# A change to a kernel

A Trainium2 kernel in Tile for eight cores. Each change is traced through the code before it is run; then its result is given, and at the end why.

## The inputs

From the reference program:

~~~python
D_MODEL = 1024
BATCH = 1
SEQ = 256
DEPTH = 2
MEM_LEN = 256
EPS = 1e-6
MIX_WIDTH = D_MODEL
GROUP_WIDTH = MIX_WIDTH // 4
GLA_HEADS = 4
GLA_DV = GROUP_WIDTH // GLA_HEADS
GLA_DK = GLA_DV // 2
GLA_RANK = 16
GLA_TAU = 16.0
GLA_CHUNK = 64
POOL_WINDOWS = (2, 4, 8, 16)
POOL_GROUPS = len(POOL_WINDOWS)
POOL_CG = GROUP_WIDTH // POOL_GROUPS
DSA_HEADS = 4
DSA_DH = GROUP_WIDTH // DSA_HEADS
IDX_HEADS = 8
IDX_DIM = 32
DSA_TOPK_MAX = 256
DSA_QBLOCK = 128
SGU_GROUPS = 4
SGU_CHUNK = 128
SGU_CG = GROUP_WIDTH // SGU_GROUPS
REL_BUCKETS = 32
REL_MAX_DIST = 128
XA_HEADS = 4
XA_DH = 64
D_FF = 2816
N_EXPERTS = 8
TOP_K = 2
D_FF_EXPERT = 3584
IN_SPLITS = (
    GLA_HEADS * GLA_DK, GLA_HEADS * GLA_DK, GROUP_WIDTH, GROUP_WIDTH, GLA_RANK,
    GROUP_WIDTH,
    GROUP_WIDTH, GROUP_WIDTH, GROUP_WIDTH, IDX_HEADS * IDX_DIM, IDX_DIM, IDX_HEADS,
    2 * GROUP_WIDTH,
)
IN_WIDTH = sum(IN_SPLITS)
kernel_name = 'hybrid_parallel_group_block'
F32 = jnp.float32
~~~

The reference program's inputs, by name, type and shape, before any split over the cores:

~~~text
x: bfloat16 [1, 256, 1024]
mem: bfloat16 [1, 256, 1024]
rel_bias: bfloat16 [32, 4]
final_norm: bfloat16 [1024]
norm_mix: bfloat16 [2, 1024]
w_in: bfloat16 [2, 1024, 2616]
gla_wa2: bfloat16 [2, 16, 128]
gla_ba: bfloat16 [2, 128]
gla_norm: bfloat16 [2, 256]
pool_w: bfloat16 [2, 4, 64, 64]
pool_b: bfloat16 [2, 4, 64]
pool_scale: bfloat16 [2, 256]
sgu_ln_g: bfloat16 [2, 256]
sgu_ln_b: bfloat16 [2, 256]
sgu_w: bfloat16 [2, 4, 128, 128]
sgu_b: bfloat16 [2, 4, 128]
w_out: bfloat16 [2, 1024, 1024]
norm_xa: bfloat16 [2, 1024]
norm_mem: bfloat16 [2, 1024]
xa_wq: bfloat16 [2, 1024, 256]
xa_wkv: bfloat16 [2, 1024, 512]
xa_wo: bfloat16 [2, 256, 1024]
norm_ffn: bfloat16 [2, 1024]
ffn_w1: bfloat16 [1, 1024, 2816]
ffn_w3: bfloat16 [1, 1024, 2816]
ffn_w2: bfloat16 [1, 2816, 1024]
router: bfloat16 [1, 1024, 8]
moe_w1: bfloat16 [1, 8, 1024, 3584]
moe_w3: bfloat16 [1, 8, 1024, 3584]
moe_w2: bfloat16 [1, 8, 3584, 1024]
~~~

## The kernel

This version passes the check below. Parts that the changes do not touch are left out, as marked.

~~~python
import math
import numpy as np
import ml_dtypes
import concourse.bass as bass
from concourse import mybir
from concourse.kernels.custom_comms.mesh import (
    tile_mesh_allgather_device,
    tile_mesh_alltoall_device,
    tile_mesh_reducescatter_device,
)
G8 = [list(range(8))]
BF = mybir.dt.bfloat16
F16 = mybir.dt.float16
F32 = mybir.dt.float32
AF = mybir.ActivationFunctionType
OP = mybir.AluOpType
AX = mybir.AxisListType
EPS = 1e-6
NEG = -1e30
CAP = 128
ALL8 = ("core_a", "core_b", "hbm")
G4 = ("core_b", "hbm")
# ... lines 23 to 45 left out
def _rel_bucket_onehot():
    d = 255 - np.arange(512)
    n = np.maximum(d, 0)
    nf = np.maximum(n, 1).astype(np.float32)
    large = 16 + (np.log(nf / np.float32(16)) / np.float32(math.log(8.0)) * np.float32(16)).astype(np.int32)
    large = np.minimum(large, 31)
    b = np.where(n < 16, n, large)
    oh = np.zeros((33, 512), np.float32)
    vis = d >= 0
    oh[b[vis], np.arange(512)[vis]] = 8.0
    oh[32, ~vis] = -240000.0
    return oh
def _pool_band():
    out = np.zeros((8, 128, 2, 128), np.float32)
    for pid in range(8):
        hf, g = pid // 4, pid % 4
        win = (2, 4, 8, 16)[g]
        for i in range(128):
            t = hf * 128 + i
            cnt = min(t + 1, win)
            for s in range(max(0, t - win + 1), t + 1):
                out[pid, s % 128, int(s // 128 != hf), i] += 1.0 / cnt
            out[pid, i, 0, i] -= 1.0
    return out.reshape(8, 128, 256)
def kernel(tc, ins, outs):
    nc = tc.nc
    bfn = ml_dtypes.bfloat16
    ar = np.arange(128)
    ident = np.eye(128, dtype=np.float32)
    anti = np.fliplr(ident).copy()
    blk = ((ar[:, None] // 64 == ar[None, :] // 64) & (ar[:, None] <= ar[None, :])).astype(np.float32)
    triu = (ar[:, None] <= ar[None, :]).astype(np.float32)
# ... lines 78 to 83 left out
    iota1 = np.tile(np.arange(1, 257, dtype=np.float32), (128, 1))
# ... lines 85 to 94 left out
    bias_dram = nc.dram_tensor("bias_scratch", [512], BF)
    pools = []
    def mkpool(**kw):
        p = tc.tile_pool(**kw)
        pools.append(p)
        return p.__enter__()
    cp = mkpool(name="cp", bufs=1)
    wp = mkpool(name="wp", bufs=1)
    ap = mkpool(name="ap", bufs=1)
    pp = mkpool(name="pp", bufs=6, space=bass.MemoryType.PSUM)
    pq = mkpool(name="pq", bufs=2, space=bass.MemoryType.PSUM)
    side = [False]
    def ps(name="ps", dt=F32, cols=512, parts=128):
        return (pq if side[0] else pp).tile([128, 512 if dt == F32 else 1024], dt, name=name, tag="c" if side[0] else "b")
    pid_s = nc.sync.partition_id()
# ... lines 110 to 115 left out
    TABLE = (AF.Exp, AF.Ln, AF.Gelu_apprx_tanh, AF.Tanh, AF.Silu)
    def nosync(frm, to):
        tc.add_manual_dep(frm.ins, to.ins.name, mybir.DependencyInfo(mybir.DependencyClass.NoSync, mybir.DependencyReason.DATA), reason="order")
    def act_set(name):
        i = nc.scalar.preload_act_table_set(name)
        for o in seg["ops"]:
            nosync(i, o)
        seg["ops"] = []
        seg["load"] = i
    act_set("natural_log_exp_and_others")
    xt = ap.tile([32, 1024], BF, name="xt", tag="t2a")
    nc.sync.dma_start(out=xt[:], in_=ins["x"][0])
    cbt = cp.tile([128, 768], BF, name="cbt")
    nc.scalar.dma_start(out=cbt[:, 0:128], in_=c_bf[:, 0:128])
    grow0 = cp.tile([16, 128], BF, name="grow0")
    nc.sync.dma_start(out=grow0[:], in_=ins["norm_mix"].rearrange("l (k p) -> (l k) p", p=128))
    mt = ap.tile([32, 1024], BF, name="mt", tag="t2b")
    nc.scalar.dma_start(out=mt[:], in_=ins["mem"][0])
    grow = cp.tile([56, 128], BF, name="grow")
    for i, nm in enumerate(("norm_mem", "norm_xa", "norm_ffn")):
        nc.scalar.dma_start(out=grow[16 * i : 16 * i + 16, :], in_=ins[nm].rearrange("l (k p) -> (l k) p", p=128))
    nc.scalar.dma_start(out=grow[48:56, :], in_=ins["final_norm"].rearrange("(k p) -> k p", p=128))
    I_b, J_b, BLK, TRIU, STRI, ONE = (cbt[:, i * 128 : (i + 1) * 128] for i in range(6))
    epsc = cp.tile([128, 1], F32, name="epsc")
    nc.vector.memset(epsc[:], EPS)
    ONEc = cp.tile([128, 1], F32, name="onec")
    nc.vector.memset(ONEc[:], 1.0)
    ones_h = cp.tile([128, 128], F16, name="ones_h")
    nc.vector.memset(ones_h[:], 1.0)
    gT0 = cp.tile([128, 16], BF, name="gT0")
    gT = cp.tile([128, 56], BF, name="gT")
# ... lines 147 to 149 left out
    def bc(a, shape):
        return a.to_broadcast(shape)
    def pace(d, after):
        for i in after if isinstance(after, (list, tuple)) else (after,):
            if i is not None:
                tc.add_manual_dep(d.ins, i.ins.name, mybir.DependencyInfo(mybir.DependencyClass.Sync, mybir.DependencyReason.DATA), reason="pace")
    OFF = dict(aq=0, ak=128, av=256, ag=512, lr=768, bu=784, cq=1040, ck=1296, cv=1552, qi=1808, ki=2064, wi=2096, du=2104, dv=2360)
    WIN = 1256
    def load_win(l, first=None, rest=None):
        w = wp.tile([128, 8, WIN], BF, name=f"win{l}", tag="win")
        src = ins["w_in"][l]
        def ld(c0, start, n, after=None):
            v = src[:, start : start + n] if isinstance(start, int) else src[:, bass.ds(start, n)]
            i = nc.sync.dma_start(out=w[:, :, c0 : c0 + n], in_=v.rearrange("(k p) c -> p k c", p=128))
            if after is not None:
                pace(i, after)
        ld(512, OFF["qi"], 296, first)
        ld(808, OFF["dv"], 256, first)
        nc.vector.tensor_copy(w[:, :, 128:256].rearrange("p k (j c) -> p k j c", j=4), bc(w[:, :, 768:800].unsqueeze(2), [128, 8, 4, 32]))
        r = rest() if callable(rest) else rest
        ld(64, g_s * 64 + OFF["ck"], 64, first)
        ld(0, g_s * 32 + OFF["ak"], 32, first)
        ld(32, OFF["lr"], 32, first)
        ld(256, g_s * 32 + OFF["aq"], 64, first)
        ld(320, g_s * 64 + OFF["cq"], 64, first)
        ld(1064, g_s * 64 + OFF["av"], 64, r)
        ld(1128, g_s * 64 + OFF["cv"], 64, r)
        ld(1192, g_s * 64 + OFF["bu"], 64, r)
        ld(384, g_s * 64 + OFF["ag"], 64, r)
        ld(448, g_s * 64 + OFF["du"], 64, r)
        return w
    def load_wout(l, after=None):
        w = wp.tile([128, 4, 2, 1024], BF, name=f"wout{l}", tag="wout")
        src = ins["w_out"][l].rearrange("(m h g p) c -> h m p g c", m=2, h=2, g=4, p=64)
        for m in range(2):
            for h in range(2):
                pace(nc.sync.dma_start(out=w[64 * h : 64 * h + 64, :, m, :], in_=src[h, m]), after)
        return w
    def load_xw(l, after=None):
        w = wp.tile([128, 4096], BF, name=f"xw{l}", tag="xw")
        wq = w[:, 0:2048].rearrange("p (k c) -> p k c", k=8)
        wo = w[:, 2048:4096].rearrange("p (k c) -> p k c", k=2)
        pace(nc.sync.dma_start(out=wq, in_=ins["xa_wq"][l].rearrange("(k p) c -> p k c", p=128)), after)
        pace(nc.sync.dma_start(out=wo, in_=ins["xa_wo"][l].rearrange("(k p) c -> p k c", p=128)), after)
        return wq, wo
    hT = cp.tile([128, 8, 32], F32, name="hT")
    def act(out, in_, f, bias=None, scale=None, **kw):
        i = act_raw(out, in_, f, bias, scale, **kw)
        if f in TABLE:
            nosync(i, seg["load"])
            seg["ops"].append(i)
        return i
    def act_raw(out, in_, f, bias=None, scale=None, **kw):
        a = dict(kw)
        if bias is not None:
            a["bias"] = bias
        if scale is not None:
            a["scale"] = scale
        return nc.scalar.activation(out, in_, f, **a)
    def warm(src, n):
        o = side[0]
        side[0] = True
        p = ps("warm")
        side[0] = o
        v = src[:].rearrange("p k t -> p (k t)")
        for _ in range(n):
            nc.tensor.matmul(p[:, 0:256], ones_h[:], v, start=True, stop=True)
    done = {}
    def rms(src, gain, name, out_dt=F16):
        sq = ap.tile([128, 8, 32], F16, name="rms_sq", bufs=2)
        act(sq[:], src[:], AF.Square)
        p = ps("rms_ps")
        for k in range(8):
            nc.tensor.matmul(p[:, 0:32], ones_h[:], sq[:, k, :], start=k == 0, stop=k == 7)
        warm(sq, 4)
        hg = src
        if gain is not None:
            hg = ap.tile([128, 8, 32], F32, name="rms_hg", tag="rms_hg", bufs=2)
            nc.vector.tensor_tensor(out=hg[:], in0=src[:], in1=bc(gain.unsqueeze(2), [128, 8, 32]), op=OP.mult)
        ln = ap.tile([128, 32], F32, name="rms_ln", bufs=2)
        act(ln[:], p[:, 0:32], AF.Ln, bias=epsc[:], scale=1.0 / 1024)
        act(ln[:], ln[:], AF.Exp, scale=-0.5)
        o = ap.tile([128, 8, 32], out_dt, name=name, bufs=1)
        done["rms"] = nc.vector.tensor_tensor(out=o[:], in0=hg[:], in1=bc(ln[:].unsqueeze(1), [128, 8, 32]), op=OP.mult)
        return o
    def tin(src, dst):
        p = ps("tin", BF)
        for k in range(8):
            nc.tensor.transpose(p[:, 32 * k : 32 * k + 32], src[:, 128 * k : 128 * k + 128], I_b[0:32, 0:32])
        nc.vector.tensor_copy(dst[:].rearrange("p k t -> p (k t)"), p[:, 0:256])
    def gather_hn(hn, name):
        o = ap.tile([128, 8, 8, 32], F16, name="hn_all", tag="hn_all", bufs=1)
        tile_mesh_allgather_device(tc, o[:].rearrange("p r k t -> p r (k t)"), hn[:].rearrange("p k t -> p (k t)"), "R p f -> S p R f", replica_groups=G8)
        return o
# ... lines 244 to 249 left out
    hn_all = gather_hn(hn, "mix0")
    warm(hn, 8)
    side[0] = True
# ... lines 253 to 255 left out
    mT = ap.tile([128, 8, 32], F32, name="mT")
    tin(mt, mT)
    mn = rms(mT, None, "mn")
    mn_all = ap.tile([128, 8, 8, 32], F16, name="mn_all", tag="part")
    tile_mesh_allgather_device(tc, mn_all[:].rearrange("p r k t -> p r (k t)"), mn[:].rearrange("p k t -> p (k t)"), "R p f -> S p R f", replica_groups=G8)
    side[0] = False
    nc.sync.dma_start(out=cbt[:, 128:768], in_=c_bf[:, 128:768])
    SMASKt = cp.tile([128, 256], F32, name="SMASKt")
    nc.gpsimd.memset(SMASKt[:], 1.0)
    nc.gpsimd.memset(SMASKt[:].rearrange("p (c i) -> p c i", i=64)[:, :, 0:1], 0.0)
    SMASK = SMASKt[:]
    IOTAt = cp.tile([128, 256], F32, name="IOTAt")
    nc.gpsimd.iota(IOTAt[:], [[1, 256]], base=1, channel_multiplier=0, allow_small_or_imprecise_dtypes=True)
    IOTA1 = IOTAt[:]
    I_h = cp.tile([128, 128], F16, name="I_h")
    nc.gpsimd.tensor_copy(I_h[:], I_b)
    hft = cp.tile([128, 258], F32, name="hft")
    nc.sync.dma_start(out=hft[:], in_=c_hf[bass.ds(hf_s, 1), :, :].rearrange("o p c -> p (o c)"))
    CAUS, HF, NHF = hft[:, 0:256], hft[:, 256:257], hft[:, 257:258]
    band = cp.tile([128, 2, 128], BF, name="band")
    nc.sync.dma_start(out=band[:], in_=c_band[bass.ds(pid_s, 1), :, :].rearrange("o p (a t) -> p (o a) t", a=2))
    oh = cp.tile([33, 512], BF, name="oh")
    nc.sync.dma_start(out=oh[:], in_=c_oh[:, :])
    rb = cp.tile([33, 1], BF, name="rb")
    nc.vector.memset(rb[:], 1.0)
    nc.sync.dma_start(out=rb[0:32, :], in_=ins["rel_bias"][:, :])
    wa2 = cp.tile([128, 2, 32], BF, name="wa2")
    nc.sync.dma_start(out=wa2[32:48, :, :], in_=ins["gla_wa2"].rearrange("l r c -> r l c"))
    prm = cp.tile([128, 16], BF, name="prm")
# ... lines 285 to 290 left out
    prf = cp.tile([128, 16], F32, name="prf")
    nc.gpsimd.tensor_copy(prf[:], prm[:])
    plw = cp.tile([64, 2, 64], BF, name="plw")
    nc.sync.dma_start(out=plw[:], in_=ins["pool_w"].rearrange("l o c d -> c (l o) d"))
    lng = cp.tile([128, 2, 64], BF, name="lng")
    lnb = cp.tile([128, 2, 64], BF, name="lnb")
    nc.sync.dma_start(out=lng[:], in_=ins["sgu_ln_g"].rearrange("l c -> (l c)").partition_broadcast(128).rearrange("p (l c) -> p l c", l=2))
    nc.sync.dma_start(out=lnb[:], in_=ins["sgu_ln_b"].rearrange("l c -> (l c)").partition_broadcast(128).rearrange("p (l c) -> p l c", l=2))
    sgw = cp.tile([128, 2, 128], BF, name="sgw")
    nc.sync.dma_start(out=sgw[:], in_=ins["sgu_w"].rearrange("l o t s -> t (l o) s"))
    sgb = cp.tile([1, 2, 128], BF, name="sgb")
    nc.sync.dma_start(out=sgb[:], in_=ins["sgu_b"].rearrange("l o t -> o l t"))
    ZB = cp.tile([128, 128], BF, name="ZB")
    nc.gpsimd.memset(ZB[:], 0.0)
    kv_k = cp.tile([64, 2, 256], F16, name="kv_k")
    kv_v = cp.tile([128, 2, 2, 64], F16, name="kv_v")
    late = {}
    def late_loads():
        wkv = cp.tile([128, 2, 8, 64], BF, name="wkv")
        nc.sync.dma_start(out=wkv[:], in_=ins["xa_wkv"].rearrange("l (k p) c -> p l k c", p=128))
        late["wkv"] = wkv
        rtb = cp.tile([128, 8, 8], BF, name="rtb")
        nc.sync.dma_start(out=rtb[:], in_=ins["router"][0].rearrange("(k p) e -> p k e", p=128))
        rtf = cp.tile([128, 8, 8], F32, name="rtf")
        nc.gpsimd.tensor_copy(rtf[:], rtb[:])
        late["rtf"] = rtf
    def kv_compute():
        wkv = late["wkv"]
        side[0] = True
        wg = cp.tile([128, 2, 8, 64], F16, name="wkvg")
        mnc = ap.tile([128, 8, 256], F16, name="mnc", tag="hn_all")
        nc.gpsimd.tensor_copy(mnc[:].rearrange("p k (r t) -> p k r t", r=8), mn_all[:].rearrange("p r k t -> p k r t"))
        for l in range(2):
            nc.gpsimd.tensor_tensor(out=wg[:, l], in0=wkv[:, l], in1=bc(gains["norm_mem"][:, l, :].unsqueeze(2), [128, 8, 64]), op=OP.mult)
        for l in range(2):
            p = ps("kvk")
            for k in range(8):
                nc.tensor.matmul(p[0:64, 0:256], wg[:, l, k, :], mn_all[:, :, k, :], start=k == 0, stop=k == 7)
            nc.scalar.copy(kv_k[:, l, :], p[0:64, 0:256])
            p = ps("kvv")
            for a in range(2):
                for k in range(8):
                    nc.tensor.matmul(p[:, 64 * a : 64 * a + 64], mnc[:, k, 128 * a : 128 * a + 128], wg[:, l, k, :], start=k == 0, stop=k == 7)
            nc.scalar.copy(kv_v[:, l].rearrange("p a c -> p (a c)"), p[:, 0:128])
        kv12 = ap.tile([128, 6144], F16, name="kv12", tag="kv12")
        kA = kv12[0:64, 0:4096].rearrange("p (r f) -> p r f", r=8)
        vA = kv12[:, 4096:6144].rearrange("p (r f) -> p r f", r=8)
        tile_mesh_allgather_device(tc, kA, kv_k[:].rearrange("p l m -> p (l m)"), "R p f -> S p R f", replica_groups=G8)
        tile_mesh_allgather_device(tc, vA, kv_v[:].rearrange("p l a c -> p (l a c)"), "R p f -> S p R f", replica_groups=G8)
        side[0] = False
        return kA, vA
    Tb = cp.tile([128, 256], BF, name="Tb")
    def bias_prep(after):
        p = ps("bias")
        nc.tensor.matmul(p[0:1, 0:512], rb[0:33, :], oh[0:33, :], start=True, stop=True)
        bv = cp.tile([1, 512], BF, name="bv")
        nosync(nc.scalar.copy(bv[:], p[0:1, 0:512]), after)
        nc.sync.dma_start(out=bias_dram[:].unsqueeze(0), in_=bv[:])
        nc.sync.dma_start(out=Tb[:, 0:128], in_=bass.AP(bias_dram, 128, [[1, 128], [1, 128]]))
        nc.sync.dma_start(out=Tb[:, 128:256], in_=bass.AP(bias_dram, (1 - hf_s) * 256, [[1, 128], [1, 128]]))
    sgT = cp.tile([128, 2, 128], BF, name="sgT")
    def sgu_prep():
        for l in range(2):
            p = ps("sgt", BF)
            nc.tensor.transpose(p[:, 0:128], sgw[:, l, :], I_b)
            nosync(nc.vector.tensor_tensor(out=sgT[:, l, :], in0=p[:, 0:128], in1=TRIU, op=OP.mult), done["hno2"])
    m1 = ins["moe_w1"][0, 0].rearrange("(k p) f -> p k f", p=128)
    m3 = ins["moe_w3"][0, 0].rearrange("(k p) f -> p k f", p=128)
    m2 = ins["moe_w2"][0, 0].rearrange("(f p) c -> p f c", p=128)
    pieces = [(src, i) for i in range(14) for src in (m1, m3)]
    wtiles = []
    def prefetch(n, after=None):
        for _ in range(n):
            src, i = pieces[len(wtiles)]
            t = wp.tile([128, 8, 256], BF, name=f"mp{len(wtiles)}", tag=f"mp{len(wtiles)}")
            pace(nc.sync.dma_start(out=t[:], in_=src[:, :, 256 * i : 256 * i + 256]), after)
            wtiles.append(t[:])
    def prefetch_area(tag, n, after=None):
        big = wp.tile([128, n, 8, 256], BF, name="ma_" + tag, tag=tag)
        for j in range(n):
            src, i = pieces[len(wtiles)]
            pace(nc.sync.dma_start(out=big[:, j], in_=src[:, :, 256 * i : 256 * i + 256]), after)
            wtiles.append(big[:, j])
    def mixers(l, hn_all, win):
        hno = ap.tile([128, 2, 8, 128], F16, name="hno", tag="hno")
        first = nc.vector.tensor_copy(hno[:, 0].rearrange("p k (r t) -> p k r t", r=4), hn_all[:, bass.ds(hf_v * 4, 4), :, :].rearrange("p r k t -> p k r t"))
        done["hno2"] = nc.vector.tensor_copy(hno[:, 1].rearrange("p k (r t) -> p k r t", r=4), hn_all[:, bass.ds(4 - hf_v * 4, 4), :, :].rearrange("p r k t -> p k r t"))
        second = done["hno2"]
        hh = lambda k: hno[:, 0, k, :]
        def wst(c0, n, full):
            p = ps("z")
            for k in range(8):
                if full:
                    nc.tensor.matmul(p[0:n, 0:256], win[:, k, c0 : c0 + n], hno[:, :, k, :], start=k == 0, stop=k == 7)
                else:
                    nc.tensor.matmul(p[0:n, 0:128], win[:, k, c0 : c0 + n], hh(k), start=k == 0, stop=k == 7)
            return p
        qiT = ap.tile([128, 2, 128], F16, name="qiT")
        for j in range(2):
            p = wst(512 + 128 * j, 128, False)
            nc.vector.tensor_copy(qiT[:, j, :], p[:, 0:128])
        kiT = ap.tile([128, 256], F16, name="kiT")
        p = wst(128, 128, True)
        kic = nc.scalar.copy(kiT[:], p[:, 0:256])
        if l == 0:
            side[0] = True
            bias_prep(kic)
            side[0] = False
        pn2 = ps("n2")
        for k in range(8):
            nc.tensor.matmul(pn2[:, 0:264], hh(k), win[:, k, 800:1064], start=k == 0, stop=k == 7)
        wi = ap.tile([128, 8], F32, name="wi")
        nc.vector.tensor_copy(wi[:], pn2[:, 0:8])
        sc = ap.tile([128, 256], F32, name="sc")
        scw = ap.tile([128, 256], F32, name="scw")
        rl = ap.tile([128, 4, 512], F32, name="rl", tag="rl")
# ... lines 407 to 412 left out
        for h in range(8):
# ... lines 414 to 417 left out
            else:
                acc = sc if h % 2 == 0 else scw
                nc.vector.scalar_tensor_tensor(out=acc[:], in0=r, scalar=wi[:, h : h + 1], in1=CAUS if h == 0 else acc[:], op0=OP.mult, op1=OP.add)
        nc.vector.tensor_tensor(out=sc[:], in0=sc[:], in1=scw[:], op=OP.add)
        z1 = ap.tile([128, 256], F16, name="z1")
        p = wst(0, 128, True)
        nc.scalar.copy(z1[:], p[:, 0:256])
        z3 = ap.tile([128, 128], F16, name="z3")
        p = wst(256, 128, False)
        nc.scalar.copy(z3[:], p[:, 0:128])
        zt = ap.tile([128, 2, 192], F16, name="zt")
        for a in range(2):
            p = ps("n1")
            for k in range(8):
                nc.tensor.matmul(p[:, 0:192], hno[:, a, k, :], win[:, k, 1064:1256], start=k == 0, stop=k == 7)
            nc.scalar.copy(zt[:, a, :], p[:, 0:192])
        p4 = wst(384, 128, False)
        pl = ps("lg")
        nc.tensor.matmul(pl[0:32, 0:256], wa2[32:48, l, :], z1[32:48, :], start=True, stop=True)
        side[0] = True
        plg = ps("lgt")
        side[0] = False
        nc.tensor.matmul(plg[:, 0:256], J_b, Tb[:], start=True, stop=False)
        nc.tensor.matmul(plg[:, 0:256], z3[64:128, :], z1[64:128, :], start=False, stop=True)
        if l == 0:
            side[0] = True
            sgu_prep()
            side[0] = False
            late_loads()
            late["kA"], late["vA"] = kv_compute()
        gv = ap.tile([128, 256], F32, name="gv")
        act_set("gelu_apprx_tanh_and_others")
        act(gv[:], pn2[:, 8:264], AF.Gelu_apprx_tanh)
        gu = ap.tile([128, 128], F32, name="gu")
        act(gu[64:128, :], p4[64:128, 0:128], AF.Gelu_apprx_tanh)
        tg = ap.tile([64, 128], F32, name="tg")
        act(tg[:], p4[0:64, 0:128], AF.Tanh, scale=0.5)
        act_set("natural_log_exp_and_others")
        gs = ap.tile([64, 128], F32, name="gs")
        nc.vector.scalar_tensor_tensor(out=gs[:], in0=tg[:], scalar=1.0, in1=p4[0:64, 0:128], op0=OP.add, op1=OP.mult)
        nc.vector.tensor_scalar(out=gs[:], in0=gs[:], scalar1=prf[0:64, 2 + l : 3 + l], scalar2=0.5, op0=OP.mult, op1=OP.mult)
        st = ap.tile([128, 6], F32, name="st")
        nc.vector.bn_stats(out=st[:], in_=gv[:])
        mv = ap.tile([128, 2], F32, name="mv")
        nc.vector.bn_aggr(out=mv[:], in_=st[:])
        rs = ap.tile([128, 1], F32, name="rs")
        act(rs[:], mv[:, 1:2], AF.Ln, bias=epsc[:])
        act(rs[:], rs[:], AF.Exp, scale=-0.5)
        vn = ap.tile([128, 64], F32, name="vn")
        nc.vector.tensor_scalar(out=vn[:], in0=gv[:, bass.ds(g_v * 64, 64)], scalar1=mv[:, 0:1], scalar2=rs[:], op0=OP.subtract, op1=OP.mult)
        nc.gpsimd.tensor_tensor(out=vn[:], in0=vn[:], in1=lng[:, l, :], op=OP.mult)
        vnb = ap.tile([128, 64], F16, name="vnb")
        nc.gpsimd.tensor_tensor(out=vnb[:], in0=vn[:], in1=lnb[:, l, :], op=OP.add)
        oo = ap.tile([128, 2, 4, 2, 32], F16, name="oo")
        def dst(rows, m, c=0):
            return oo[rows, c, :, m, :]
        def as4(a):
            return a.rearrange("p (s t) -> p s t", s=4)
        ab = ap.tile([32, 256], F32, name="ab", tag="ab")
        act(ab[:], pl[0:32, 0:256], AF.Abs, bias=prf[0:32, l : l + 1])
        act(ab[:], ab[:], AF.Exp, scale=-1.0)
        act(ab[:], ab[:], AF.Ln, bias=ONEc[0:32, :])
        la = ap.tile([32, 256], F32, name="la", tag="la")
        nc.vector.tensor_scalar(out=la[:], in0=pl[0:32, 0:256], scalar1=prf[0:32, l : l + 1], scalar2=0.0, op0=OP.add, op1=OP.min)
        nc.vector.tensor_tensor(out=la[:], in0=la[:], in1=ab[:], op=OP.subtract)
        cs = ap.tile([32, 256], F32, name="cs", tag="cs")
        nc.vector.tensor_tensor_scan(out=cs[:], data0=SMASK[0:32, :], data1=la[:], initial=0.0, op0=OP.mult, op1=OP.add)
        pw = ps("poolp")
        for a in range(2):
            nc.tensor.matmul(pw[0:64, 0:128], zt[:, a, 128:192], band[:, a, :], start=a == 0, stop=a == 1)
        pTs = ap.tile([64, 128], F16, name="pTs")
        nc.scalar.copy(pTs[:], pw[0:64, 0:128])
        py = ps("pooly")
        nc.tensor.matmul(py[64:128, 0:128], plw[:, l, :], pTs[:], start=True, stop=True)
        nc.vector.tensor_scalar(out=dst(slice(64, 128), 0), in0=as4(py[64:128, 0:128]), scalar1=prf[64:128, 4 + l : 5 + l], scalar2=prf[64:128, 6 + l : 7 + l], op0=OP.add, op1=OP.mult)
        pm = ps("sgum")
        nc.tensor.matmul(pm[64:128, 0:128], vnb[:], sgT[:, l, :], start=True, stop=False)
        nc.tensor.matmul(pm[64:128, 0:128], ONE[0:1, 0:64], sgb[:, l, :], start=False, stop=True)
        nc.vector.tensor_tensor(out=dst(slice(64, 128), 1), in0=as4(pm[64:128, 0:128]), in1=as4(gu[64:128, :]), op=OP.mult)
        eb = ap.tile([32, 256], F32, name="eb", tag="eb")
        act(eb[:], cs[:], AF.Exp, scale=1.0 / 16)
        enb = ap.tile([32, 256], F32, name="enb", tag="enb")
        act(enb[:], cs[:], AF.Exp, scale=-1.0 / 16)
        qt = ap.tile([32, 128], BF, name="qt")
        nc.vector.scalar_tensor_tensor(out=qt[:], in0=z3[0:32, :], scalar=32.0 ** -0.5, in1=eb[:, 0:128], op0=OP.mult, op1=OP.mult)
        kt = ap.tile([32, 256], F32, name="kt")
        nc.vector.tensor_tensor(out=kt[:], in0=z1[0:32, :], in1=enb[:], op=OP.mult)
        kth = ap.tile([32, 128], BF, name="kth")
        nc.gpsimd.tensor_copy(kth[:], kt[:, 0:128])
        kd = ap.tile([32, 4, 64], F16, name="kd")
# ... lines 508 to 512 left out
        kdt = ap.tile([128, 2, 32], F16, name="kdt")
# ... lines 514 to 519 left out
        s1 = ap.tile([32, 64], F32, name="s1")
        nc.scalar.copy(s1[:], pkvA[0:32, 0:64])
        nc.vector.scalar_tensor_tensor(out=s1[:], in0=s1[:], scalar=eb[:, 255:256], in1=pkvB[0:32, 0:64], op0=OP.mult, op1=OP.add)
        sa = ap.tile([32, 64], F16, name="sa")
        nc.vector.tensor_scalar(out=sa[:], in0=s1[:], scalar1=HF[0:32, :], scalar2=1.0, op0=OP.mult, op1=OP.mult)
        sb = ap.tile([32, 64], F16, name="sb")
# ... lines 526 to 528 left out
        att = ap.tile([128, 128], F16, name="att")
# ... lines 530 to 534 left out
        osq = ap.tile([64, 128], F16, name="osq")
# ... lines 536 to 538 left out
        orr = ap.tile([64, 128], F32, name="orr")
# ... lines 540 to 543 left out
        m8 = ap.tile([128, 8], F32, name="m8")
# ... lines 545 to 549 left out
        pen = ap.tile([128, 256], F32, name="pen", tag="cs")
        nc.vector.tensor_scalar(out=pen[:], in0=scw[:], scalar1=-2e30, scalar2=-240000.0, op0=OP.is_gt, op1=OP.mult)
        lm = ap.tile([128, 256], F32, name="lm", tag="la")
        nc.vector.tensor_tensor(out=lm[:], in0=plg[:, 0:256], in1=pen[:], op=OP.add)
        prob = softmax(lm[:])
        pT = ps("pT", F16)
        for a in range(2):
            nc.tensor.transpose(pT[:, 128 * a : 128 * a + 128], prob[:, 128 * a : 128 * a + 128], I_h[:])
        pTs2 = ap.tile([128, 2, 128], F16, name="pTs2")
        nc.vector.tensor_copy(pTs2[:].rearrange("p a c -> p (a c)"), pT[:, 0:256])
        pc = ps("dsao")
        for a in range(2):
            nc.tensor.matmul(pc[0:64, 0:128], zt[:, a, 64:128], pTs2[:, a, :], start=a == 0, stop=a == 1)
        nc.gpsimd.tensor_copy(oo[64:128, 1], oo[64:128, 0])
        nc.gpsimd.tensor_copy(dst(slice(0, 64), 0, 1), dst(slice(0, 64), 0, 0))
        nc.vector.tensor_copy(dst(slice(0, 64), 1, 0), as4(pc[0:64, 0:128]))
        nc.scalar.copy(dst(slice(0, 64), 1, 1), as4(pc[0:64, 0:128]))
        return oo, first
    def softmax(lg):
        mx = ap.tile([128, 1], F32, name="sm_mx", bufs=2)
        nc.vector.tensor_reduce(out=mx[:], in_=lg, axis=AX.X, op=OP.max)
        nc.vector.tensor_scalar(out=mx[:], in0=mx[:], scalar1=-0.125, scalar2=1.0, op0=OP.mult, op1=OP.mult)
        e = ap.tile([128, 256], F32, name="sm_e", tag="ab")
        sm = ap.tile([128, 1], F32, name="sm_s", bufs=2)
        act(e[:], lg, AF.Exp, bias=mx[:], scale=0.125, accum_out=sm[:])
        nc.vector.reciprocal(out=sm[:], in_=sm[:])
        prob = ap.tile([128, 256], F16, name="sm_p", bufs=1)
        nc.vector.tensor_scalar(out=prob[:], in0=e[:], scalar1=sm[:], scalar2=1.0, op0=OP.mult, op1=OP.mult)
        return prob
    def out_proj(oo, wout):
        rec = ap.tile([128, 8, 2, 32], F16, name="orec")
        tile_mesh_alltoall_device(tc, rec[:].rearrange("p r m t -> p r (m t)"), oo[:].rearrange("p c s m t -> p (c s) (m t)"), replica_groups=G8)
        osel = ap.tile([128, 4, 2, 32], F16, name="osel")
        done["osel"] = nc.vector.tensor_copy(osel[:], rec[:, bass.ds(hf_v * 4, 4), :, :])
        p = ps("wo")
        for c in range(8):
            n = 0
            for g in range(4):
                for m in range(2):
                    nc.tensor.matmul(p[:, 32 * c : 32 * c + 32], wout[:, g, m, 128 * c : 128 * c + 128], osel[:, g, m, :], start=n == 0, stop=n == 7)
                    n += 1
        return nc.vector.tensor_tensor(out=hT[:].rearrange("p k t -> p (k t)"), in0=hT[:].rearrange("p k t -> p (k t)"), in1=p[:, 0:256], op=OP.add)
    def cross(l, xw, kA, vA):
        wq, wo = xw
        hq = rms(hT, gains["norm_xa"][:, l, :], "hn_xa")
        p = ps("xq")
        for h in range(4):
            for k in range(8):
                nc.tensor.matmul(p[0:64, 32 * h : 32 * h + 32], wq[:, k, 64 * h : 64 * h + 64], hq[:, k, :], start=k == 0, stop=k == 7)
        qs = ap.tile([64, 128], F16, name="xqs")
        nc.scalar.copy(qs[:], p[0:64, 0:128])
        plg = ps("xlg")
        for h in range(4):
            nc.tensor.matmul(plg[32 * h : 32 * h + 32, 0:256], qs[:, 32 * h : 32 * h + 32], kA[:, h, 256 * l : 256 * l + 256], start=True, stop=True, tile_position=(0, 32 * h))
        prob = softmax(plg[:, 0:256])
        pT = ps("xpT", F16)
        for a in range(2):
            nc.tensor.transpose(pT[:, 128 * a : 128 * a + 128], prob[:, 128 * a : 128 * a + 128], I_h[:])
        pTs = ap.tile([128, 2, 128], F16, name="xpTs")
        nc.vector.tensor_copy(pTs[:].rearrange("p a c -> p (a c)"), pT[:, 0:256])
        po = ps("xo")
        for h in range(4):
            r = slice(64 * (h % 2), 64 * (h % 2) + 64)
            c = slice(32 * (h // 2), 32 * (h // 2) + 32)
            for a in range(2):
                v = vA[:, 4 + h, 128 * l + 64 * a : 128 * l + 64 * a + 64]
                nc.tensor.matmul(po[r, c], v, pTs[:, a, 32 * h : 32 * h + 32], start=a == 0, stop=a == 1)
        os_ = ap.tile([128, 2, 32], F16, name="xos")
        nc.scalar.copy(os_[:].rearrange("p a t -> p (a t)"), po[:, 0:64])
        p = ps("xwo")
        for c in range(8):
            for a in range(2):
                nc.tensor.matmul(p[:, 32 * c : 32 * c + 32], wo[:, a, 128 * c : 128 * c + 128], os_[:, a, :], start=a == 0, stop=a == 1)
        return nc.vector.tensor_tensor(out=hT[:].rearrange("p k t -> p (k t)"), in0=hT[:].rearrange("p k t -> p (k t)"), in1=p[:, 0:256], op=OP.add)
    def reduce_add(part):
        rec = ap.tile([128, 8, 256], BF, name="prec", tag="hn_all")
        tile_mesh_alltoall_device(tc, rec[:], part[:].rearrange("p s k t -> p s (k t)"), replica_groups=G8)
        p = ps("rsum")
        for r in range(8):
            nc.tensor.matmul(p[:, 0:256], I_b, rec[:, r, :], start=r == 0, stop=r == 7)
        return nc.vector.tensor_tensor(out=hT[:].rearrange("p k t -> p (k t)"), in0=hT[:].rearrange("p k t -> p (k t)"), in1=p[:, 0:256], op=OP.add)
    def evac_part(part, p, c2, eng):
        src = p[:, 0:512].rearrange("p (c s t) -> p c s t", c=2, s=8)
        d = part[:, :, 2 * c2 : 2 * c2 + 2, :].rearrange("p s c t -> p c s t")
        if eng == 0:
            nc.scalar.copy(d, src)
        else:
            nc.vector.tensor_copy(d, src)
    def load_ffn(after=None):
        w = wp.tile([128, 8704], BF, name="ffn", tag="ffn")
        f1 = w[:, 0:2816].rearrange("p (k f) -> p k f", k=8)
        f3 = w[:, 2816:5632].rearrange("p (k f) -> p k f", k=8)
        f2 = w[:, 5632:8704].rearrange("p (a c) -> p a c", a=3)
        pace(nc.sync.dma_start(out=f1, in_=ins["ffn_w1"][0].rearrange("(k p) f -> p k f", p=128)), after)
        pace(nc.sync.dma_start(out=f3, in_=ins["ffn_w3"][0].rearrange("(k p) f -> p k f", p=128)), after)
        pace(nc.sync.dma_start(out=f2[:, 0:2, :], in_=ins["ffn_w2"][0, 0:256, :].rearrange("(a p) c -> p a c", p=128)), after)
        pace(nc.sync.dma_start(out=f2[0:96, 2, :], in_=ins["ffn_w2"][0, 256:352, :]), after)
        return f1, f3, f2
    def dense_ffn(hn_all, fw):
        f1, f3, f2 = fw
        act_set("silu_and_others")
        acts = ap.tile([128, 3, 256], BF, name="facts")
        for a, n in ((0, 128), (1, 128), (2, 96)):
            p = ps("fh")
            for j, w in ((0, f1), (1, f3)):
                for k in range(8):
                    done["ffn"] = nc.tensor.matmul(p[0:n, 256 * j : 256 * j + 256], w[:, k, 128 * a : 128 * a + n], hn_all[:, :, k, :], start=k == 0, stop=k == 7)
                    done.setdefault("ffn0", done["ffn"])
            s = ap.tile([128, 256], F32, name="fsilu", tag="rms_hg", bufs=2)
            act(s[0:n, :], p[0:n, 0:256], AF.Silu)
            nc.vector.tensor_tensor(out=acts[0:n, a, :], in0=s[0:n, :], in1=p[0:n, 256:512], op=OP.mult)
        act_set("natural_log_exp_and_others")
        part = ap.tile([128, 8, 8, 32], BF, name="part", tag="part")
        for c2 in range(4):
# ... lines 664 to 668 left out
            evac_part(part, p, c2, c2 % 2)
        return part
    oo, first = mixers(0, hn_all, win0)
    rtf = late["rtf"]
    kA, vA = late["kA"], late["vA"]
    wout0 = load_wout(0, first)
    xw0 = load_xw(0, first)
    fw = load_ffn(first)
    out_proj(oo, wout0)
    win1 = load_win(1, done["osel"], done["osel"])
    cross(0, xw0, kA, vA)
    hn = rms(hT, gains["norm_ffn"][:, 0, :], "hn_ffn")
    hn_all = gather_hn(hn, "ffn0")
    warm(hn, 10)
    part = dense_ffn(hn_all, fw)
    wout1 = load_wout(1, done["ffn0"])
    reduce_add(part)
    hn = rms(hT, gains["norm_mix"][:, 1, :], "hn_mix")
    hn_all = gather_hn(hn, "mix1")
    warm(hn, 10)
    oo, first = mixers(1, hn_all, win1)
    xw1 = load_xw(1, first)
    prefetch(12, first)
    out_proj(oo, wout1)
    prefetch(2, done["osel"])
    prefetch_area("ffn", 4, done["osel"])
    cross(1, xw1, kA, vA)
    act_set("natural_log_exp_and_others")
    hnf = rms(hT, gains["norm_ffn"][:, 1, :], "hn_moe", F32)
    hnh = ap.tile([128, 8, 32], F16, name="hnh")
    nc.scalar.copy(hnh[:], hnf[:])
    hnt = ap.tile([32, 1040], F16, name="hnt", tag="t2a")
    p = ps("hnt", F16)
    for k in range(8):
        nc.tensor.transpose(p[0:32, 128 * k : 128 * k + 128], hnh[:, k, :], I_h[:])
    nc.scalar.copy(hnt[:, 0:512], p[0:32, 0:512])
    nc.vector.tensor_copy(hnt[:, 512:1024], p[0:32, 512:1024])
    pr = ps("rt")
    for k in range(8):
        nc.tensor.matmul(pr[0:32, 0:8], hnf[:, k, :], rtf[:, k, :], start=k == 0, stop=k == 7)
    lgt = ap.tile([32, 8], F32, name="lgt")
    nc.vector.tensor_copy(lgt[:], pr[0:32, 0:8])
    rm8 = ap.tile([32, 8], F32, name="rm8")
    nc.vector.max(out=rm8[:], in_=lgt[:])
    nm1 = ap.tile([32, 1], F32, name="nm1")
    nc.vector.tensor_scalar(out=nm1[:], in0=rm8[:, 0:1], scalar1=-1.0, scalar2=1.0, op0=OP.mult, op1=OP.mult)
    re = ap.tile([32, 8], F32, name="re")
    act(re[:], lgt[:], AF.Exp, bias=nm1[:])
    rsel = ap.tile([32, 8], F32, name="rsel")
    rsm = ap.tile([32, 1], F32, name="rsm")
    nc.vector.scalar_tensor_tensor(out=rsel[:], in0=lgt[:], scalar=rm8[:, 1:2], in1=re[:], op0=OP.is_ge, op1=OP.mult, accum_out=rsm[:])
    nc.vector.reciprocal(out=rsm[:], in_=rsm[:])
    gsend = ap.tile([32, 8], F32, name="gsend")
# ... lines 722 to 724 left out
    hntok = ap.tile([128, 2, 1040], F16, name="hntok", tag="hn_all")
    tile_mesh_allgather_device(tc, hntok[:], hnt[:], "R (a p) f -> S (R p) a f", replica_groups=G8, sizes={"a": 2, "p": 16})
    gate = ap.tile([128, 2], F32, name="gate")
    gall = hntok[:, :, 1024:1040].rearrange("p a (h e) -> p a h e", h=2)
    got = nc.vector.tensor_tensor(out=gate[:].unsqueeze(2), in0=gall[:, :, 0, bass.ds(pid_v, 1)], in1=gall[:, :, 1, bass.ds(pid_v, 1)], op=OP.add)
    prefetch_area("win", 4, got)
    prefetch_area("wout", 4, got)
    prefetch_area("xw", 2, got)
    w2 = []
    for j in range(14):
        t = wp.tile([128, 2, 1024], BF, name=f"w2_{j}", tag=f"mp{j}")
        nc.sync.dma_start(out=t[:], in_=m2[:, 2 * j : 2 * j + 2, :])
        w2 += [t[:, 0, :], t[:, 1, :]]
    msk = ap.tile([128, 2], F32, name="msk")
    nc.vector.tensor_scalar(out=msk[:], in0=gate[:], scalar1=0.0, scalar2=1.0, op0=OP.is_gt, op1=OP.mult)
    mskb = ap.tile([128, 2], BF, name="mskb")
    nc.vector.tensor_copy(mskb[:], msk[:])
    psl = ps("slot")
    nc.tensor.matmul(psl[:, 0:2], STRI, mskb[:], start=True, stop=False)
    nc.tensor.matmul(psl[:, 1:2], ONE, mskb[:, 0:1], start=False, stop=True)
    slot = ap.tile([128, 2], F32, name="slot")
    nc.vector.scalar_tensor_tensor(out=slot[:], in0=psl[:, 0:2], scalar=1.0, in1=msk[:], op0=OP.add, op1=OP.mult)
    pcn = ps("cnt")
    for a in range(2):
        nc.tensor.matmul(pcn[0:1, 0:1], mskb[:, a : a + 1], ONE[:, 0:1], start=a == 0, stop=a == 1)
    cnt = ap.tile([1, 1], mybir.dt.int32, name="cnt")
    nc.vector.tensor_scalar(out=cnt[:], in0=pcn[0:1, 0:1], scalar1=1.0, scalar2=256.0, op0=OP.max, op1=OP.min)
    shp = {}
    def mark(eng, i):
        nosync(i, shp[eng][2])
        return i
    for nm, eng in (("pe", nc.tensor), ("act", nc.scalar), ("dve", nc.vector)):
        n = eng.value_load(cnt[0:1, 0:1], min_val=1, max_val=256)
# ... lines 758 to 760 left out
    def one(eng, v):
        return v.shape_from_register(shp[eng][0])
    def two(eng, v):
        return v.shape_from_register(shp[eng][1])
    sel = ap.tile([128, 2, 256], BF, name="sel")
    selg = ap.tile([128, 2, 256], BF, name="selg")
# ... lines 767 to 770 left out
    big = ap.tile([128, 2, 8, 256], BF, name="moebig", tag="rl")
    xg, yT = big[:, 0], big[:, 1]
    nc.gpsimd.memset(yT, 0.0)
    for h in range(4):
        p = ps("xg")
# ... lines 776 to 784 left out
    pgs = ap.tile([128, 2, 256], BF, name="pgs")
# ... lines 786 to 791 left out
    ac = ap.tile([128, 28, 256], BF, name="ac", tag="kv12")
    side[0] = True
    mh = [ps("mh") for _ in range(2)]
    side[0] = False
    ss = []
    for i, tg in enumerate(("eb", "enb")):
        sb_ = ap.tile([128, 256], F32, name=f"msilu{i}", tag=tg)
# ... lines 799 to 810 left out
    part = ap.tile([128, 8, 8, 32], BF, name="part", tag="part")
    yS = ap.tile([128, 2, 1024], BF, name="yS", tag="hno")
    for half in range(2):
        py = [ps("y") for _ in range(2)]
# ... lines 815 to 843 left out
    ot = ap.tile([32, 1024], BF, name="ot", tag="t2a")
# ... lines 845 to 849 left out
    oall = wp.tile([32, 8, 1024], BF, name="oall", tag="wout")
# ... lines 851 to 855 left out
~~~

## The check

Each version is built for the chip and then run in the instruction-level simulator with its race detector on. The run must end, and the outputs must be finite and agree with the reference within bounds. A version can fail by a data race, a semaphore race, a deadlock, NaN or inf, wrong values, a read of memory that it has not written, or a refusal by the build. The simulator fills memory that was never written with NaN and refuses most reads of bytes that still belong to an earlier tile. Tile gives a tile its slot at its first write; tiles of one tag take their slots in the order in which the code first writes them, while other ready work may be reordered; a deadlock over slots is found when the kernel is built.

## Change 1, to the kernel above

~~~diff
--- before.py
+++ after.py
@@ -101,8 +101,9 @@
     cp = mkpool(name="cp", bufs=1)
     wp = mkpool(name="wp", bufs=1)
     ap = mkpool(name="ap", bufs=1)
-    pp = mkpool(name="pp", bufs=6, space=bass.MemoryType.PSUM)
+    pp = mkpool(name="pp", bufs=5, space=bass.MemoryType.PSUM)
     pq = mkpool(name="pq", bufs=2, space=bass.MemoryType.PSUM)
+    pl1 = mkpool(name="pl1", bufs=1, space=bass.MemoryType.PSUM)
     side = [False]
     def ps(name="ps", dt=F32, cols=512, parts=128):
         return (pq if side[0] else pp).tile([128, 512 if dt == F32 else 1024], dt, name=name, tag="c" if side[0] else "b")
@@ -302,8 +303,6 @@
     nc.sync.dma_start(out=sgb[:], in_=ins["sgu_b"].rearrange("l o t -> o l t"))
     ZB = cp.tile([128, 128], BF, name="ZB")
     nc.gpsimd.memset(ZB[:], 0.0)
-    kv_k = cp.tile([64, 2, 256], F16, name="kv_k")
-    kv_v = cp.tile([128, 2, 2, 64], F16, name="kv_v")
     late = {}
     def late_loads():
         wkv = cp.tile([128, 2, 8, 64], BF, name="wkv")
@@ -318,31 +317,30 @@
         wkv = late["wkv"]
         side[0] = True
         wg = cp.tile([128, 2, 8, 64], F16, name="wkvg")
-        mnc = ap.tile([128, 8, 256], F16, name="mnc", tag="hn_all")
-        nc.gpsimd.tensor_copy(mnc[:].rearrange("p k (r t) -> p k r t", r=8), mn_all[:].rearrange("p r k t -> p k r t"))
         for l in range(2):
             nc.gpsimd.tensor_tensor(out=wg[:, l], in0=wkv[:, l], in1=bc(gains["norm_mem"][:, l, :].unsqueeze(2), [128, 8, 64]), op=OP.mult)
+        kvT = cp.tile([128, 256], F16, name="kvT")
         for l in range(2):
             p = ps("kvk")
+            r = slice(64 * l, 64 * l + 64)
             for k in range(8):
-                nc.tensor.matmul(p[0:64, 0:256], wg[:, l, k, :], mn_all[:, :, k, :], start=k == 0, stop=k == 7)
-            nc.scalar.copy(kv_k[:, l, :], p[0:64, 0:256])
-            p = ps("kvv")
-            for a in range(2):
-                for k in range(8):
-                    nc.tensor.matmul(p[:, 64 * a : 64 * a + 64], mnc[:, k, 128 * a : 128 * a + 128], wg[:, l, k, :], start=k == 0, stop=k == 7)
-            nc.scalar.copy(kv_v[:, l].rearrange("p a c -> p (a c)"), p[:, 0:128])
-        kv12 = ap.tile([128, 6144], F16, name="kv12", tag="kv12")
-        kA = kv12[0:64, 0:4096].rearrange("p (r f) -> p r f", r=8)
-        vA = kv12[:, 4096:6144].rearrange("p (r f) -> p r f", r=8)
-        tile_mesh_allgather_device(tc, kA, kv_k[:].rearrange("p l m -> p (l m)"), "R p f -> S p R f", replica_groups=G8)
-        tile_mesh_allgather_device(tc, vA, kv_v[:].rearrange("p l a c -> p (l a c)"), "R p f -> S p R f", replica_groups=G8)
+                nc.tensor.matmul(p[r, 0:256], wg[:, l, k, :], mn_all[:, :, k, :], start=k == 0, stop=k == 7)
+            nc.scalar.copy(kvT[r, :], p[r, 0:256])
+        p = ps("kvv", F16)
+        for a in range(2):
+            nc.tensor.transpose(p[:, 128 * a : 128 * a + 128], kvT[:, 128 * a : 128 * a + 128], I_h[:])
+        snd = cp.tile([128, 256], F16, name="kvsnd")
+        kvs = cp.tile([128, 256], F16, name="kvs")
+        nc.vector.tensor_scalar(out=kvs[:].rearrange("p (l a c) -> p l a c", l=2, a=2), in0=p[:, 0:256].rearrange("p (a l c) -> p l a c", l=2, a=2), scalar1=HF, scalar2=1.0, op0=OP.mult, op1=OP.mult)
+        nc.vector.scalar_tensor_tensor(out=snd[:], in0=kvT[:], scalar=NHF, in1=kvs[:], op0=OP.mult, op1=OP.add)
+        kv12 = ap.tile([128, 8, 256], F16, name="kv12", tag="kv12")
+        tile_mesh_allgather_device(tc, kv12[:], snd[:], "R p f -> S p R f", replica_groups=G8)
         side[0] = False
-        return kA, vA
+        return kv12
     Tb = cp.tile([128, 256], BF, name="Tb")
     def bias_prep(after):
         p = ps("bias")
-        nc.tensor.matmul(p[0:1, 0:512], rb[0:33, :], oh[0:33, :], start=True, stop=True)
+        nosync(nc.tensor.matmul(p[0:1, 0:512], rb[0:33, :], oh[0:33, :], start=True, stop=True), done["n2"])
         bv = cp.tile([1, 512], BF, name="bv")
         nosync(nc.scalar.copy(bv[:], p[0:1, 0:512]), after)
         nc.sync.dma_start(out=bias_dram[:].unsqueeze(0), in_=bv[:])
@@ -352,7 +350,7 @@
     def sgu_prep():
         for l in range(2):
             p = ps("sgt", BF)
-            nc.tensor.transpose(p[:, 0:128], sgw[:, l, :], I_b)
+            nosync(nc.tensor.transpose(p[:, 0:128], sgw[:, l, :], I_b), done["n2"])
             nosync(nc.vector.tensor_tensor(out=sgT[:, l, :], in0=p[:, 0:128], in1=TRIU, op=OP.mult), done["hno2"])
     m1 = ins["moe_w1"][0, 0].rearrange("(k p) f -> p k f", p=128)
     m3 = ins["moe_w3"][0, 0].rearrange("(k p) f -> p k f", p=128)
@@ -365,12 +363,14 @@
             t = wp.tile([128, 8, 256], BF, name=f"mp{len(wtiles)}", tag=f"mp{len(wtiles)}")
             pace(nc.sync.dma_start(out=t[:], in_=src[:, :, 256 * i : 256 * i + 256]), after)
             wtiles.append(t[:])
-    def prefetch_area(tag, n, after=None):
-        big = wp.tile([128, n, 8, 256], BF, name="ma_" + tag, tag=tag)
-        for j in range(n):
+    areas = {}
+    def prefetch_area(tag, n, j0, j1, after=None):
+        if tag not in areas:
+            areas[tag] = wp.tile([128, n, 8, 256], BF, name="ma_" + tag, tag=tag)
+        for j in range(j0, j1):
             src, i = pieces[len(wtiles)]
-            pace(nc.sync.dma_start(out=big[:, j], in_=src[:, :, 256 * i : 256 * i + 256]), after)
-            wtiles.append(big[:, j])
+            pace(nc.sync.dma_start(out=areas[tag][:, j], in_=src[:, :, 256 * i : 256 * i + 256]), after)
+            wtiles.append(areas[tag][:, j])
     def mixers(l, hn_all, win):
         hno = ap.tile([128, 2, 8, 128], F16, name="hno", tag="hno")
         first = nc.vector.tensor_copy(hno[:, 0].rearrange("p k (r t) -> p k r t", r=4), hn_all[:, bass.ds(hf_v * 4, 4), :, :].rearrange("p r k t -> p k r t"))
@@ -392,13 +392,9 @@
         kiT = ap.tile([128, 256], F16, name="kiT")
         p = wst(128, 128, True)
         kic = nc.scalar.copy(kiT[:], p[:, 0:256])
-        if l == 0:
-            side[0] = True
-            bias_prep(kic)
-            side[0] = False
         pn2 = ps("n2")
         for k in range(8):
-            nc.tensor.matmul(pn2[:, 0:264], hh(k), win[:, k, 800:1064], start=k == 0, stop=k == 7)
+            done["n2"] = nc.tensor.matmul(pn2[:, 0:264], hh(k), win[:, k, 800:1064], start=k == 0, stop=k == 7)
         wi = ap.tile([128, 8], F32, name="wi")
         nc.vector.tensor_copy(wi[:], pn2[:, 0:8])
         sc = ap.tile([128, 256], F32, name="sc")
@@ -432,11 +428,13 @@
                 nc.tensor.matmul(p[:, 0:192], hno[:, a, k, :], win[:, k, 1064:1256], start=k == 0, stop=k == 7)
             nc.scalar.copy(zt[:, a, :], p[:, 0:192])
         p4 = wst(384, 128, False)
+        if l == 0:
+            side[0] = True
+            bias_prep(kic)
+            side[0] = False
         pl = ps("lg")
         nc.tensor.matmul(pl[0:32, 0:256], wa2[32:48, l, :], z1[32:48, :], start=True, stop=True)
-        side[0] = True
-        plg = ps("lgt")
-        side[0] = False
+        plg = pl1.tile([128, 512], F32, name="lgt", tag="d")
         nc.tensor.matmul(plg[:, 0:256], J_b, Tb[:], start=True, stop=False)
         nc.tensor.matmul(plg[:, 0:256], z3[64:128, :], z1[64:128, :], start=False, stop=True)
         if l == 0:
@@ -444,7 +442,7 @@
             sgu_prep()
             side[0] = False
             late_loads()
-            late["kA"], late["vA"] = kv_compute()
+            late["kv"] = kv_compute()
         gv = ap.tile([128, 256], F32, name="gv")
         act_set("gelu_apprx_tanh_and_others")
         act(gv[:], pn2[:, 8:264], AF.Gelu_apprx_tanh)
@@ -589,18 +587,19 @@
                     nc.tensor.matmul(p[:, 32 * c : 32 * c + 32], wout[:, g, m, 128 * c : 128 * c + 128], osel[:, g, m, :], start=n == 0, stop=n == 7)
                     n += 1
         return nc.vector.tensor_tensor(out=hT[:].rearrange("p k t -> p (k t)"), in0=hT[:].rearrange("p k t -> p (k t)"), in1=p[:, 0:256], op=OP.add)
-    def cross(l, xw, kA, vA):
+    def cross(l, xw, kv):
         wq, wo = xw
         hq = rms(hT, gains["norm_xa"][:, l, :], "hn_xa")
+        lr = slice(64 * l, 64 * l + 64)
         p = ps("xq")
         for h in range(4):
             for k in range(8):
-                nc.tensor.matmul(p[0:64, 32 * h : 32 * h + 32], wq[:, k, 64 * h : 64 * h + 64], hq[:, k, :], start=k == 0, stop=k == 7)
-        qs = ap.tile([64, 128], F16, name="xqs")
-        nc.scalar.copy(qs[:], p[0:64, 0:128])
+                nc.tensor.matmul(p[lr, 32 * h : 32 * h + 32], wq[:, k, 64 * h : 64 * h + 64], hq[:, k, :], start=k == 0, stop=k == 7)
+        qs = ap.tile([128, 128], F16, name="xqs")
+        nc.scalar.copy(qs[lr, :], p[lr, 0:128])
         plg = ps("xlg")
         for h in range(4):
-            nc.tensor.matmul(plg[32 * h : 32 * h + 32, 0:256], qs[:, 32 * h : 32 * h + 32], kA[:, h, 256 * l : 256 * l + 256], start=True, stop=True, tile_position=(0, 32 * h))
+            nc.tensor.matmul(plg[32 * h : 32 * h + 32, 0:256], qs[lr, 32 * h : 32 * h + 32], kv[lr, h, :], start=True, stop=True, tile_position=(64 * l, 32 * h))
         prob = softmax(plg[:, 0:256])
         pT = ps("xpT", F16)
         for a in range(2):
@@ -612,7 +611,7 @@
             r = slice(64 * (h % 2), 64 * (h % 2) + 64)
             c = slice(32 * (h // 2), 32 * (h // 2) + 32)
             for a in range(2):
-                v = vA[:, 4 + h, 128 * l + 64 * a : 128 * l + 64 * a + 64]
+                v = kv[:, 4 + h, 128 * l + 64 * a : 128 * l + 64 * a + 64]
                 nc.tensor.matmul(po[r, c], v, pTs[:, a, 32 * h : 32 * h + 32], start=a == 0, stop=a == 1)
         os_ = ap.tile([128, 2, 32], F16, name="xos")
         nc.scalar.copy(os_[:].rearrange("p a t -> p (a t)"), po[:, 0:64])
@@ -670,13 +669,14 @@
         return part
     oo, first = mixers(0, hn_all, win0)
     rtf = late["rtf"]
-    kA, vA = late["kA"], late["vA"]
+    kv = late["kv"]
     wout0 = load_wout(0, first)
     xw0 = load_xw(0, first)
     fw = load_ffn(first)
+    prefetch(4, first)
     out_proj(oo, wout0)
     win1 = load_win(1, done["osel"], done["osel"])
-    cross(0, xw0, kA, vA)
+    cross(0, xw0, kv)
     hn = rms(hT, gains["norm_ffn"][:, 0, :], "hn_ffn")
     hn_all = gather_hn(hn, "ffn0")
     warm(hn, 10)
@@ -688,11 +688,12 @@
     warm(hn, 10)
     oo, first = mixers(1, hn_all, win1)
     xw1 = load_xw(1, first)
-    prefetch(12, first)
+    prefetch(10, first)
+    prefetch_area("ffn", 4, 0, 1, first)
     out_proj(oo, wout1)
-    prefetch(2, done["osel"])
-    prefetch_area("ffn", 4, done["osel"])
-    cross(1, xw1, kA, vA)
+    prefetch_area("ffn", 4, 1, 4, done["osel"])
+    prefetch_area("win", 4, 0, 4, done["osel"])
+    cross(1, xw1, kv)
     act_set("natural_log_exp_and_others")
     hnf = rms(hT, gains["norm_ffn"][:, 1, :], "hn_moe", F32)
     hnh = ap.tile([128, 8, 32], F16, name="hnh")
@@ -727,9 +728,8 @@
     gate = ap.tile([128, 2], F32, name="gate")
     gall = hntok[:, :, 1024:1040].rearrange("p a (h e) -> p a h e", h=2)
     got = nc.vector.tensor_tensor(out=gate[:].unsqueeze(2), in0=gall[:, :, 0, bass.ds(pid_v, 1)], in1=gall[:, :, 1, bass.ds(pid_v, 1)], op=OP.add)
-    prefetch_area("win", 4, got)
-    prefetch_area("wout", 4, got)
-    prefetch_area("xw", 2, got)
+    prefetch_area("wout", 4, 0, 4, got)
+    prefetch_area("xw", 2, 0, 2, got)
     w2 = []
     for j in range(14):
         t = wp.tile([128, 2, 1024], BF, name=f"w2_{j}", tag=f"mp{j}")
~~~

### Trace

1. The diff, in order.
- PSUM pools: `pp` goes from 6 to 5 buffers, `pq` stays at 2, and `pl1` is new with 1.
- `kv_k` and `kv_v` are removed.
- `kv_compute`: `mnc` and the token-major matmuls go. `kvT`, two transposes, `kvs` and `snd` come in. One allgather into `kv12` [128,8,256] replaces two.
- `bias_prep` and `sgu_prep`: their PE instructions gain a NoSync edge to `done["n2"]`.
- `prefetch_area`: takes a piece range and keeps its tiles in `areas`.
- `mixers`: `bias_prep` moves after `p4`, and `plg` moves to `pl1`, tag "d".
- `cross`: queries and keys sit on partitions 64l to 64l+63, and values are read from `kv`.
- Main sequence: the prefetches move earlier.

2. PSUM space. Each `ps` tile is 512 F32 or 1024 two-byte elements, 2 KiB, one bank. 5 + 2 + 1 = 8 banks of 8. The sum fits exactly.

3. Can five `pp` slots block in `mixers`? `pn2` stays until the Gelu, `p4` until the Gelu, Tanh and `gs`, and `pl` until `ab` and `la`. Those are three long holders. `wst` and "n1" tiles before them each end in a ScalarE or VectorE copy that needs nothing later on PE. At `pw` three slots may be held and `pw`, `py` take the others. `pm` then needs a release: `pTs` releases `pw`, or the Gelu releases `pn2`. The Gelu waits for `act_set`, whose edges go to earlier activations only. No release printed here depends on `pm`. The long-lived `plg` is outside this pool.
The lines for the indexer loop, part of GLA and part of the MoE phase are left out, so their PSUM use is not assumed. In the printed MoE lines `py` holds two `pp` slots and `mh` two `pq` slots. No cycle appears.

4. `pl1` and `pq`. `lgt` is written in layer 0 and last read by `lm`; the layer-1 `lgt` reuses the slot after that read. The layer-1 write depends on layer 0, not the reverse. In `pq` the layer-0 order is bias, sgt, sgt, kvk, kvk, kvv. The third tile needs `bv` copied or the first `sgT` product made, the fourth and fifth need `sgT` products, and the sixth needs the first `kvT` copy. The second `kvT` copy needs no further slot. This closes.

5. Moved `bias_prep`. Does any reader of `Tb` come first? The printed reader is `nc.tensor.matmul(plg[:, 0:256], J_b, Tb[:], ...)`, and the call precedes it. `done["n2"]` is assigned in the `pn2` loop before both `bias_prep` and `sgu_prep`. Since `nosync(frm, to)` makes `frm` follow `to`, both edges point backward and cannot form a ring by themselves. `rb` and `oh` are loaded earlier.

6. `kvT`, by hand. For l=0, `p[0:64, 0:256]` accumulates eight matmuls with M=64, N=256; for l=1 a fresh tile receives partitions 64 to 127. Each copy reads exactly the half written. Together they fill all 128 rows of `kvT`, with row 64l+c and column m. The rhs `mn_all[:, :, k, :]` runs r then t, so m = 32r+t, the order the removed `mnc` had. Output at 64 gives column position 64, legal by the Trainium skill's TensorE page, where column position follows the output's start partition.

7. Transposes. Input, identity and output are F16. For a=0 columns 0:128, for a=1 columns 128:256: both are contiguous, even and word-aligned, the case in which the Trainium skill's PSUM page states each two-byte element lands at its own address. Element p[i,128a+64l+c] is token 128a+i. The view `p (a l c) -> p l a c` into `(l a c)` puts it at `kvs[i,128l+64a+c]`. Example: l=1, a=0, c=5 reads column 69 and writes column 133. This is the index that `cross` uses.

8. Is the select right and legal? `kvs` is VectorE with PSUM in, SBUF out; `snd` takes `kvT` and `kvs`, both SBUF at partition 0, with the fp32 pointer `NHF`. `hft` is loaded before the call. The contents of `c_hf` are left out; existing use of `HF` for carrying first-half state agrees with HF = half number, and the name NHF with its complement. Ranks 0 to 3 then send keys, ranks 4 to 7 values, matching `kv[lr, h, :]` and `kv[:, 4 + h, ...]`. Both terms are finite and fully written, so multiplying by zero adds no NaN.

9. Receive tile. `kv12` has 8 x 256 F16 = 4096 bytes; the later `ac` of tag kv12 has 28 x 256 x 2 = 14336 bytes, so the slot is set by `ac`. The allgather source [128,256] and destination [128,8,256] fit "R p f -> S p R f". The constants pool loses 1024 + 512 and gains 3 x 512 bytes: no growth. With `mnc` gone, tag hn_all passes from the first gathered tile to the ffn0 gather directly; Tile orders that write after the `hno` reads. Remote readiness is inside the collective, and the printed prec to mix1 succession uses the same slot in the same manner.

10. `cross`. Layer 0: rows 0:64, `tile_position=(0, 32h)`. Layer 1: `qs[64:128]` and `kv[64:128, h, :]` start at 64, `tile_position=(64, 32h)`, so both operands match the row position. The h=0 and h=3 outputs are partitions 0:32 and 96:128, separate quadrants of one bank with a common row tile; each `start` clears only its quadrant. Rows `lr` of `p` are all written before `qs[lr]` copies them, and the matmul reads only those rows of `qs`. Values contract token partitions against `pTs`, again consistent.

11. Prefetch count. 4 + 10 = 14 single pieces, then ffn 1 + 3, win 4, wout 4, xw 2: 28 of 28 in the old list order. Areas: 16384 bytes against ffn 17408, win 20096 and wout 16384; xw 8192 against 8192. Does an early area overwrite live weights? The ffn area follows layer-0 `dense_ffn`; win follows all `win1` reads in `mixers(1)`; wout and xw come after their readers. Tile makes each first write await the release. Pieces 1 to 3 write disjoint `j` ranges. `first` and `done["osel"]` exist at their calls and precede the paced DMAs.

12. Weighing. The riskiest new access is the merged K/V payload, closed by the `(a l c)` to `(l a c)` mapping together with the `lr` operands at row position 64l. The tightest resource is PSUM at eight banks with five in `pp`; no printed wait ring uses it up. The residual doubt is in left-out PSUM use. The forecast is a pass.

Verdict before the run: it passes the check (chance of passing: 83 in 100).

### Result

The version passed the check.

## Why change 1 passed

A near version read memory that it had not written, or went out of bounds:

~~~text
concourse.bass_interp.WorkerFailure: Worker process crashed during simulation: 1 (exit code 1), 2 (exit code 1), 3 (exit code 1), 4 (exit code 1), 5 (exit code 1), 6 (exit code 1), 7 (exit code 1), 8 (exit code 1)
Worker 1 raised RuntimeError: Attempt to read data for sbuf tensor Tb_287 (id: 44) accessed memory that's uninitialized
(The other workers' errors are in this exception's `raised`, and on stderr.)
~~~

From that version to this one:

~~~diff
--- before.py
+++ after.py
@@ -429,4 +429,8 @@
             nc.scalar.copy(zt[:, a, :], p[:, 0:192])
         p4 = wst(384, 128, False)
+        if l == 0:
+            side[0] = True
+            bias_prep(kic)
+            side[0] = False
         pl = ps("lg")
         nc.tensor.matmul(pl[0:32, 0:256], wa2[32:48, l, :], z1[32:48, :], start=True, stop=True)
@@ -436,5 +440,4 @@
         if l == 0:
             side[0] = True
-            bias_prep(kic)
             sgu_prep()
             side[0] = False
~~~

The place where this change could most easily have broken is the moved producer of `Tb`. `Tb = cp.tile(...)` is written only inside `bias_prep`, by the two DMAs from `bias_dram` into `Tb[:, 0:128]` and `Tb[:, 128:256]`. Its first printed reader is `nc.tensor.matmul(plg[:, 0:256], J_b, Tb[:], start=True, stop=False)`. In the passing version the call `bias_prep(kic)` stands after `p4 = wst(384, 128, False)` and before that matmul, so Tile sees the write first and makes the matmul wait for both DMAs.

The near version made the call in the block with `sgu_prep()`, after the `plg` matmul. Tile traces dependencies in code order, so that read had no earlier writer to wait for, and the later DMAs could only be ordered behind it. The simulator reported it: `sbuf tensor Tb_287` was read while uninitialized, in worker 1, the only worker whose error the message prints. The deciding rule, that a read waits only for writes issued before it in the code, comes from how Tile tracks accesses; the message confirms the unwritten read.

The key/value merge also holds: `p (a l c) -> p l a c` into `(l a c)` gives the columns `128 * l + 64 * a` that `cross` reads.

On a chip. No chip run of this version is shown, and a pass in the simulator leaves that open.

The trace in hindsight. The forecast was right. Step 5 decided it: "The printed reader is" the `plg` matmul, "and the call precedes it." Step 11's "Tile makes each first write await the release" and its count of 28 pieces (4 + 10 + 4 + 4 + 4 + 2) hold.

Step 9 says "the constants pool loses 1024 + 512 and gains 3 x 512 bytes". `kv_k` is 2 x 256 x 2 = 1024 bytes, `kv_v` 2 x 2 x 64 x 2 = 512, and three [128,256] F16 tiles are 3 x 512 = 1536, so that count is right too.

Step 3 left the omitted PSUM uses open and step 8 inferred the `c_hf` contents; the pass settles both for the simulator.

To carry over. When a helper that fills a constant tile is moved later in a Tile kernel, check that its call still stands before the first instruction in code order that reads the tile.
